# A change to a kernel

A Trainium2 kernel in Tile. Each change is traced through the code before it is run; then its result is given, and at the end why.

## The inputs

From the reference program:

~~~python
D_MODEL = 2048
BATCH = 1
SEQ = 256
DEPTH = 1
PLE_DIM = 256
MIX_W = D_MODEL
HGRN_W = MIX_W // 2
CONV_W = MIX_W - HGRN_W
HGRN_HEAD_DIM = 128
HGRN_HEADS = HGRN_W // HGRN_HEAD_DIM
HGRN_CHUNK = 64
CONV_K = 3
CONV_GROUPS = 8
D_FF = 5632
EPS = 1e-6
MIX_IN = 4 * HGRN_W + 3 * CONV_W
SPLITS = [HGRN_W, 2 * HGRN_W, 3 * HGRN_W, 4 * HGRN_W,
          4 * HGRN_W + CONV_W, 4 * HGRN_W + 2 * CONV_W]
kernel_name = "hymba_hgrn2_shortconv_macaron"
_first_inputs = setup_inputs
_narrow_inputs = setup_inputs
~~~

The reference program's inputs, by name, type and shape:

~~~text
x: float32 [1, 256, 2048]
p: float32 [1, 1, 256, 256]
norm_ffn1: float32 [1, 2048]
ffn1_gate: float32 [1, 2048, 5632]
ffn1_up: float32 [1, 2048, 5632]
ffn1_down: float32 [1, 5632, 2048]
norm_mix: float32 [1, 2048]
w_in: float32 [1, 2048, 7168]
conv_w: float32 [1, 3, 1024]
hgrn_lb_logits: float32 [2, 1024]
hgrn_norm: float32 [1, 128]
conv_norm: float32 [1, 1024]
w_out: float32 [1, 2048, 2048]
norm_ffn2: float32 [1, 2048]
ffn2_gate: float32 [1, 2048, 5632]
ffn2_up: float32 [1, 2048, 5632]
ffn2_down: float32 [1, 5632, 2048]
norm_ple: float32 [1, 2048]
w_ple: float32 [1, 256, 2048]
w_ple_gate: float32 [1, 2048, 2048]
norm_final: float32 [2048]
~~~

## The kernel

This version passes the check below.

~~~python
from contextlib import ExitStack
import concourse.bass as bass
import concourse.tile as tile
from concourse import mybir
from concourse._compat import with_exitstack
F32 = mybir.dt.float32
F32R = mybir.dt.float32r
I32 = mybir.dt.int32
AF = mybir.ActivationFunctionType
ALU = mybir.AluOpType
PSUM = bass.MemoryType.PSUM
P = 128
T = 256
T2 = 2 * T
NB = 16
NF = 44
NH = 8
EPS = 1e-6
MAGIC = float(0x5F3759DF)
STAGES = (2, 8, 32)
HW = 2 * NH
NM = 64 + 192 * len(STAGES)
C_FFN1, C_MIX, C_FFN2, C_PLE, C_FIN = 0, 16, 32, 48, 64
C_HN, C_CN, C_CW, C_LB, C_SEL, C_ID = 80, 81, 89, 113, 129, 139
NCST = C_ID + P
RAW_BUFS = 3
LOAD_AHEAD = 3
SPLIT_AHEAD = 2
class Step:
    def __init__(self, src, nk, mm, epi=None):
        self.src, self.nk, self.mm, self.epi = src, nk, mm, epi
        self.hooks = []
        self.before = self.after = None
@with_exitstack
def kernel_body(
    ctx: ExitStack, tc: tile.TileContext,
    xT, pT, cst_d, masks_d, w_first, w1g, w1u, w1d, w_in, w_i, w_out, w2g, w2u, w2d, w_pe, w_pg, out,
):
    nc = tc.nc
    V, A, TE = nc.vector, nc.scalar, nc.tensor
    const = ctx.enter_context(tc.tile_pool(name="const", bufs=1))
    wpool = ctx.enter_context(tc.tile_pool(name="wpool", bufs=4))
    tmp = ctx.enter_context(tc.tile_pool(name="tmp", bufs=2))
    psum = ctx.enter_context(tc.tile_pool(name="psum", bufs=8, space=PSUM))
    hT = const.tile([P, NB, T], F32, name="hT")
    xs = const.tile([P, NB, T2], F32R, name="xs")
    cst = const.tile([P, NCST], F32, name="cst")
    ones = const.tile([P, P], F32, name="ones")
    ones_r = const.tile([P, P], F32R, name="ones_r")
    sel = const.tile([P, 2 * P], F32R, name="sel")
    acc = const.tile([P, T], F32, name="acc")
    rb = const.tile([P, T], F32, name="rb")
    rt = const.tile([P, 2], F32, name="rt")
    lb = const.tile([P, NH], F32, name="lb")
    oml = const.tile([P, NH], F32, name="oml")
    ident = cst[:, C_ID:C_ID + P]
    def tt(shape=(P, T), dtype=F32, tag="t", bufs=6):
        return tmp.tile(list(shape), dtype, tag=tag, name=tag, bufs=bufs)
    def new_raw(s):
        s.raw = wpool.tile([P, NB, P], F32, tag="raw", name="raw", bufs=RAW_BUFS)
    def new_parts(s):
        s.half = s.nk // 2
        s.parts = [tuple(wpool.tile([P, NB // 2, P], F32R, tag=t, name=t) for t in ("hi", "lo"))
                   for _ in range(2)]
    def load_piece(s, a, b):
        nc.sync.dma_start(s.raw[:, a:b, :], s.src[:, a:b, :])
    def split_piece(s, a, b):
        hi, lo = s.parts[a // s.half]
        r, sl = s.raw[:, a:b, :], slice(a % s.half, a % s.half + b - a)
        A.activation(hi[:, sl, :], r, AF.Copy)
        V.tensor_tensor(lo[:, sl, :], r, hi[:, sl, :].bitcast(F32), ALU.subtract)
    def load(s, n=1):
        new_raw(s)
        for i in range(n):
            load_piece(s, i * s.nk // n, (i + 1) * s.nk // n)
    def split(s):
        new_parts(s)
        for k0 in (0, s.half):
            split_piece(s, k0, k0 + s.half)
    def product(hi, lo, m, ps, first, last):
        if not first:
            TE.matmul(ps[:, T:], lo, m[:, :T], start=False, stop=False)
        TE.matmul(ps, hi, m, start=first, stop=last)
        if first:
            TE.matmul(ps[:, T:], lo, m[:, :T], start=False, stop=False)
    def product_one(hi, lo, m, ps, first, last):
        TE.matmul(ps[:, :T], lo, m[:, :T], start=first, stop=False)
        TE.matmul(ps[:, :T], hi, m[:, T:], start=False, stop=False)
        TE.matmul(ps[:, :T], hi, m[:, :T], start=False, stop=last)
    def weights(s, k):
        hi, lo = s.parts[k // s.half]
        return hi[:, k % s.half, :], lo[:, k % s.half, :]
    def products(s, ps, rhs, start=True, stop=True, ks=None, one=False):
        ks = range(s.nk) if ks is None else ks
        f = product_one if one else product
        for i, k in enumerate(ks):
            f(*weights(s, k), rhs(k), ps, start and i == 0, stop and i == len(ks) - 1)
    def new_ps():
        return psum.tile([P, T2], F32, tag="ps", name="ps")
    def halves(ps):
        t = tt()
        A.activation(t, ps[:, T:], AF.Copy)
        V.tensor_tensor(t, ps[:, :T], t, ALU.add)
        return t
    def scaled(ps, dst=None):
        t = halves(ps)
        dst = t if dst is None else dst
        V.tensor_tensor(dst, t, rb, ALU.mult)
        return dst
    def sig(src):
        s = tt(tag="s", bufs=3)
        A.activation(s, src, AF.Sigmoid)
        return s
    def two(dst, src):
        A.activation(dst[:, :T], src, AF.Copy)
        V.tensor_tensor(dst[:, T:], src, dst[:, :T].bitcast(F32), ALU.subtract)
    def two_scaled(dst, src, col):
        A.activation(dst[:, :T], src, AF.Copy, scale=col)
        V.scalar_tensor_tensor(dst[:, T:], src, col, dst[:, :T].bitcast(F32), ALU.mult, ALU.subtract)
    def rsqrt(dst, v):
        V.tensor_scalar(dst.bitcast(I32), v.bitcast(I32), -0.5, MAGIC, ALU.mult, ALU.add)
        for _ in range(3):
            t = tt(shape=dst.shape)
            V.scalar_tensor_tensor(t, v, -0.5, dst, ALU.mult, ALU.mult)
            V.tensor_tensor(t, t, dst, ALU.mult)
            V.scalar_tensor_tensor(dst, t, 1.5, dst, ALU.add, ALU.mult)
    def square_sum(j):
        if j == 0:
            A.activation(acc, hT[:, 0, :], AF.Square)
        else:
            t = tt()
            A.activation(t, hT[:, j, :], AF.Square)
            V.tensor_tensor(acc, acc, t, ALU.add)
    def prep(j, c_gain):
        two_scaled(xs[:, j, :], hT[:, j, :], cst[:, c_gain + j:c_gain + j + 1])
    def row_scale():
        ps = new_ps()
        TE.matmul(ps[:, :T], ones, acc, start=True, stop=True)
        v = tt()
        V.tensor_scalar(v, ps[:, :T], 1.0 / (NB * P), EPS, ALU.mult, ALU.add)
        rsqrt(rb, v)
    def token_sum(ps, src, i, first, last):
        TE.matmul(ps[i][:, 0:1], src[:, i * P:(i + 1) * P], ones[:, 0:1], start=first, stop=last)
    def token_scale(ps):
        v = tt(shape=(P, 2), tag="v2", bufs=1)
        for i in range(2):
            V.tensor_scalar(v[:, i:i + 1], ps[i][:, 0:1], 1.0 / (NB * P), EPS, ALU.mult, ALU.add)
        rsqrt(rt, v)
    def residual(ps, j, c, c_gain, one=False):
        if one:
            V.scalar_tensor_tensor(hT[:, j, :], ps[:, :T], c, hT[:, j, :], ALU.mult, ALU.add)
            prep(j, c_gain)
            square_sum(j)
            return
        t = tt()
        A.activation(t, ps[:, T:], AF.Copy, scale=c)
        V.tensor_tensor(t, hT[:, j, :], t, ALU.add)
        V.scalar_tensor_tensor(hT[:, j, :], ps[:, :T], c, t, ALU.mult, ALU.add)
        prep(j, c_gain)
        square_sum(j)
    steps = []
    def at(i, f):
        steps[i].hooks.append(f)
    def add(*a, **k):
        steps.append(Step(*a, **k))
        return len(steps) - 1
    st = {}
    def gemm_in(epi, one=False):
        def mm(s):
            s.ps = new_ps()
            products(s, s.ps, lambda k: xs[:, k, :], one=one)
        return mm, (lambda s: epi(s.ps))
    def ffn(wg, wu, wd, c_next):
        def g_epi(ps):
            g = scaled(ps)
            s = sig(g)
            V.tensor_tensor(g, g, s, ALU.mult)
            st["g"] = g
        def u_epi(f):
            def epi(ps):
                u = scaled(ps)
                V.tensor_tensor(u, u, st["g"], ALU.mult)
                two(st["hid"][:, f, :], u)
            return epi
        i0 = len(steps)
        for f in range(NF):
            add(wg[f], NB, *gemm_in(g_epi))
            add(wu[f], NB, *gemm_in(u_epi(f)))
        def open_hid(s):
            st["pool"] = ExitStack()
            pool = st["pool"].enter_context(tc.tile_pool(name="hidp", bufs=1))
            st["hid"] = pool.tile([P, NF, T2], F32R, name="hid")
        def close_hid(s):
            st["pool"].close()
        steps[i0].before = open_hid
        for j in range(NB):
            for ci, (k0, n) in enumerate(((0, 16), (16, 16), (32, 12))):
                def mm(s, ci=ci, k0=k0, j=j):
                    if ci == 0:
                        st["d"] = new_ps()
                    products(s, st["d"], lambda k: st["hid"][:, k0 + k, :], start=ci == 0, stop=ci == 2,
                             one=j == NB - 1)
                epi = (lambda s, j=j: residual(st["d"], j, 0.5, c_next, j == NB - 1)) if ci == 2 else None
                add(wd[j][:, k0:k0 + n, :], n, mm, epi)
        steps[-1].after = close_hid
        return i0
    def mixer():
        i0 = len(steps)
        m = {}
        def open_mix(s):
            st["pool"] = ExitStack()
            m1 = st["pool"].enter_context(tc.tile_pool(name="mix1", bufs=1))
            m["Y"] = m1.tile([P, NH, T], F32, name="Y")
            m["Q"] = m1.tile([P, NH, T], F32, name="Q")
            m["masks"] = m1.tile([P, NM], F32, name="masks")
            m["m1"] = m1
            m["ub"] = [m1.tile([P, T + 2], F32, name=f"ub{i}") for i in range(2)]
            nc.sync.dma_start(m["masks"], masks_d)
            for u in m["ub"]:
                nc.gpsimd.memset(u[:, 0:2], 0.0)
            st["hg"] = ExitStack()
            m2 = st["hg"].enter_context(tc.tile_pool(name="mix2", bufs=1))
            m["K"] = m2.tile([P, NH, T], F32, name="K")
            m["f"] = m2.tile([P, NH * T], F32, name="f")
            m["t12"] = m2.tile([P, NH * T // 8], F32, name="t12")
            m["tot"] = [m2.tile([P, NH * T // n], F32, name=f"tot{n}") for n in (*STAGES, P)]
            m["V"] = m2.tile([P, 2, NH, P], F32, name="V")
            m["S"] = m2.tile([P, NH, 3, P], F32, name="S")
            m["M"] = m2.tile([P, HW, 192], F32, name="M")
            nc.gpsimd.memset(m["S"], 0.0)
        def close_hgrn():
            st["hg"].close()
            st["outp"] = ExitStack()
            m3 = st["outp"].enter_context(tc.tile_pool(name="mix3", bufs=1))
            m["out"] = m3.tile([P, NB, T2], F32R, name="mixout")
        def i_mm(kc):
            def mm(s):
                if kc == 0:
                    st["iv"] = new_ps(), new_ps()
                for k in range(4):
                    hi, lo = (t[:, 4 * (k % 2):4 * (k % 2) + 4, :].rearrange("p a c -> p (a c)")
                              for t in s.parts[k // 2])
                    for w, ps in enumerate(st["iv"]):
                        x = xs[:, 4 * kc + k, :]
                        x_hi, x_lo = x[:, w * P:(w + 1) * P], x[:, T + w * P:T + (w + 1) * P]
                        TE.matmul(ps, x_lo, hi, start=kc == 0 and k == 0, stop=False)
                        TE.matmul(ps, x_hi, lo, start=False, stop=False)
                        TE.matmul(ps, x_hi, hi, start=False, stop=kc == 3 and k == 3)
            return mm
        def i_epi(h0):
            for w, ps in enumerate(st["iv"]):
                A.activation(m["V"][:, w, h0:h0 + 4, :].rearrange("p h v -> p (h v)"), ps, AF.Copy,
                             scale=rt[:, w:w + 1])
        def q_of(h):
            return m["M"][:, 2 * h:2 * h + 2, :P]
        def windows(a):
            return a.rearrange("p (w t) -> p w t", w=2)
        def q_epi(h):
            def epi(ps):
                z = scaled(ps)
                V.tensor_tensor(q_of(h), windows(z), windows(sig(z)), ALU.mult)
            return epi
        def f_epi(h):
            def epi(ps):
                z = scaled(ps)
                s = sig(z)
                f = m["f"][:, h * T:(h + 1) * T]
                V.tensor_scalar(f, s, oml[:, h:h + 1], lb[:, h:h + 1], ALU.mult, ALU.add)
                A.activation(m["K"][:, h, :], f, AF.Copy, scale=-1.0, bias=1.0)
                V.tensor_tensor(windows(m["Q"][:, h, :]), q_of(h), windows(f), ALU.mult)
            return epi
        def pairs(a):
            return a.rearrange("p (b two) -> p b two", two=2)
        def base_moving():
            q = pairs(m["Q"].rearrange("p h t -> p (h t)"))
            A.activation(m["M"][:, :, P:], q[:, :, 1].rearrange("p (w b) -> p w b", w=HW), AF.Copy)
        def base_scores(h):
            ps = new_ps().rearrange("p (w t) -> p w t", w=2)
            for w in range(2):
                TE.matmul(ps[:, w, :192], m["K"][:, h, w * P:(w + 1) * P], m["M"][:, 2 * h + w, :],
                          start=True, stop=True)
            V.copy_predicated(m["S"][:, h, 0::2, :],
                              ident.bitcast(I32).unsqueeze(1).broadcast_to([P, 2, P]), ps[:, :, :P])
            V.copy_predicated(m["S"][:, h, 0::2, 1::2],
                              m["masks"][:, :64].bitcast(I32).unsqueeze(1).broadcast_to([P, 2, 64]),
                              ps[:, :, P:192])
        def base_update():
            f = pairs(m["f"])
            q = pairs(m["Q"].rearrange("p h t -> p (h t)"))
            k = pairs(m["K"].rearrange("p h t -> p (h t)"))
            V.tensor_tensor(q[:, :, 1], q[:, :, 1], f[:, :, 0], ALU.mult)
            V.tensor_tensor(m["tot"][0], f[:, :, 0], f[:, :, 1], ALU.mult)
            V.tensor_tensor(k[:, :, 0], k[:, :, 0], f[:, :, 1], ALU.mult)
        def fours(a, L):
            return a.rearrange("p h t -> p (h t)").rearrange("p (b j l) -> p b j l", j=4, l=L)
        def stage_moving(si):
            L = STAGES[si]
            n, nb = NH * T // (4 * L), P // (4 * L)
            t = m["tot"][si].rearrange("p (b j) -> p b j", j=4)
            t12 = m["t12"][:, :n]
            q = m["Q"].rearrange("p h (w t) -> p (h w) t", w=2).rearrange("p w (b j l) -> p w b j l", j=4, l=L)
            M = m["M"]
            A.activation(M[:, :, :96].rearrange("p w (b l) -> p w b l", b=nb),
                         q[:, :, :, 1:4, :].rearrange("p w b j l -> p w b (j l)"), AF.Copy)
            V.tensor_tensor(t12, t[:, :, 1], t[:, :, 2], ALU.mult)
            V.tensor_tensor(M[:, :, 160:].rearrange("p w (b l) -> p w b l", b=nb), q[:, :, :, 3, :],
                            t12.rearrange("p (w b) -> p w b", w=HW).unsqueeze(3).broadcast_to([P, HW, nb, L]),
                            ALU.mult)
            d2 = M[:, :, 96:160].rearrange("p w (b j l) -> p w b j l", b=nb, j=2)
            tw = m["tot"][si].rearrange("p (w b j) -> p w b j", w=HW, j=4)
            for j in range(2):
                V.tensor_tensor(d2[:, :, :, j, :], q[:, :, :, 2 + j, :],
                                tw[:, :, :, 1 + j:2 + j].broadcast_to([P, HW, nb, L]), ALU.mult)
        def stage_factors(si):
            n = NH * T // (4 * STAGES[si])
            t = m["tot"][si].rearrange("p (b j) -> p b j", j=4)
            t12 = m["t12"][:, :n]
            F = m["f"][:, :6 * n].rearrange("p (b j) -> p b j", j=6)
            A.activation(F[:, :, 0::5], t[:, :, 0::3], AF.Copy)
            V.tensor_tensor(F[:, :, 1::3], t[:, :, 0::2], t[:, :, 1::2], ALU.mult)
            V.tensor_tensor(F[:, :, 2:4], t[:, :, 0::3], t12.unsqueeze(2).broadcast_to([P, n, 2]), ALU.mult)
            V.tensor_tensor(m["tot"][si + 1], F[:, :, 1], F[:, :, 4], ALU.mult)
        def stage_scores(si, h):
            L = STAGES[si]
            nb = P // (4 * L)
            ps = new_ps().rearrange("p (w t) -> p w t", w=2)
            for w in range(2):
                TE.matmul(ps[:, w, :192], m["K"][:, h, w * P:(w + 1) * P], m["M"][:, 2 * h + w, :],
                          start=True, stop=True)
            c = 0
            for d in (1, 2, 3):
                n = 32 * (4 - d)
                dst = m["S"][:, h, 0::2, :].rearrange("p w (b l) -> p w b l", b=nb)[:, :, :, d * L:]
                msk = m["masks"][:, 64 + 192 * si + c:64 + 192 * si + c + n].bitcast(I32)
                V.copy_predicated(
                    dst, msk.rearrange("p (b l) -> p b l", b=nb).unsqueeze(1).broadcast_to([P, 2, nb, n // nb]),
                    ps[:, :, c:c + n].rearrange("p w (b l) -> p w b l", b=nb))
                c += n
        def stage_update(si, which):
            L = STAGES[si]
            n = NH * T // (4 * L)
            F = m["f"][:, :6 * n].rearrange("p (b j) -> p b j", j=6)
            a = fours(m[which], L)
            a = a[:, :, 1:4, :] if which == "Q" else a[:, :, 0:3, :]
            F = F[:, :, 0:3] if which == "Q" else F[:, :, 3:6]
            V.tensor_tensor(a, a, F.unsqueeze(3).broadcast_to([P, n, 3, L]), ALU.mult)
        def cross():
            for h0 in range(0, NH, 4):
                ps = new_ps().rearrange("p (h t) -> p h t", h=4)
                for h in range(4):
                    TE.matmul(ps[:, h, :], m["K"][:, h0 + h, :P], m["Q"][:, h0 + h, P:],
                              start=True, stop=True)
                A.activation(m["S"][:, h0:h0 + 4, 1, :], ps, AF.Copy)
        def pv(h0):
            ps = new_ps().rearrange("p (h t) -> p h t", h=2)
            for i in range(2):
                h = h0 + i
                TE.matmul(ps[:, i, :], m["V"][:, 0, h, :], m["S"][:, h, 0:2, :], start=True, stop=False)
                TE.matmul(ps[:, i, P:], m["V"][:, 1, h, :], m["S"][:, h, 2, :], start=False, stop=True)
            A.activation(m["Q"][:, h0:h0 + 2, :], ps, AF.Copy)
        def sq_parts(src):
            sq = tt()
            A.activation(sq, src, AF.Square)
            d = m["m1"].tile([P, T2], F32R, tag="sq", name="sq", bufs=2)
            two(d, sq)
            return d
        def stat(key, g, d, first, last):
            if first:
                st[key] = new_ps()
            e = sel[:, P - g:2 * P - g]
            TE.matmul(st[key][:, :T], e, d[:, :T], start=first, stop=False)
            TE.matmul(st[key][:, :T], e, d[:, T:], start=False, stop=last)
        def stat_done(key):
            v = tt()
            V.tensor_scalar(v, st[key][:, :T], 1.0 / P, EPS, ALU.mult, ALU.add)
            r = tt()
            rsqrt(r, v)
            rs = st["rs", key] = m["m1"].tile([P, T], F32R, tag="rs", name="rs", bufs=2)
            A.activation(rs, r, AF.Copy)
            V.tensor_scalar(r, r, cst[:, C_SEL + 9:C_SEL + 10], None, ALU.mult)
            V.scalar_tensor_tensor(rs, rs.bitcast(F32), cst[:, C_SEL + 8:C_SEL + 9], r, ALU.mult, ALU.add)
        def norm_rows(key, g):
            d = m["m1"].tile([P, T], F32R, tag="nr", name="nr", bufs=4)
            A.activation(d, st["rs", key].bitcast(F32), AF.Copy, scale=cst[:, C_SEL + g:C_SEL + g + 1])
            st["nr" + key, g] = d
        def norm(key, g, t):
            ps = new_ps()
            TE.matmul(ps[:, :T], ones_r, st["nr" + key, g], start=True, stop=True)
            V.tensor_tensor(t, ps[:, :T], t, ALU.mult)
        def c_epi(ps):
            st["c"] = scaled(ps)
        def v_epi(c):
            def epi(ps):
                u = m["ub"][c % 2]
                t = halves(ps)
                V.tensor_tensor(t, t, st["c"], ALU.mult)
                V.tensor_tensor(u[:, 2:], t, rb, ALU.mult)
                y = m["Y"][:, c, :]
                w = [cst[:, C_CW + j * NH + c:C_CW + j * NH + c + 1] for j in range(3)]
                V.tensor_scalar(y, u[:, 0:T], w[0], None, ALU.mult)
                V.scalar_tensor_tensor(y, u[:, 1:T + 1], w[1], y, ALU.mult, ALU.add)
                V.scalar_tensor_tensor(y, u[:, 2:T + 2], w[2], y, ALU.mult, ALU.add)
            return epi
        def b_epi(c):
            def epi(ps):
                t = scaled(ps)
                y = m["Y"][:, c, :]
                V.tensor_tensor(y, y, t, ALU.mult)
                st["sqy", c] = sq_parts(y)
            return epi
        def g_epi(h):
            def epi(ps):
                z = scaled(ps)
                s = sig(z)
                V.scalar_tensor_tensor(z, z, cst[:, C_HN:C_HN + 1], s, ALU.mult, ALU.mult)
                V.tensor_tensor(z, z, m["Q"][:, h, :], ALU.mult)
                two(m["out"][:, h, :], z)
            return epi
        for h0 in (0, 4):
            for kc in range(4):
                add(w_i[h0 + kc], NB, i_mm(kc), (lambda s, h0=h0: i_epi(h0)) if kc == 3 else None)
        for h in range(NH):
            add(w_in[h], NB, *gemm_in(q_epi(h)))
            add(w_in[NH + h], NB, *gemm_in(f_epi(h)))
        c0 = len(steps)
        for c in range(NH):
            add(w_in[5 * NH + c], NB, *gemm_in(c_epi))
            add(w_in[6 * NH + c], NB, *gemm_in(v_epi(c)))
            add(w_in[4 * NH + c], NB, *gemm_in(b_epi(c)))
        g0 = len(steps)
        for h in range(NH):
            add(w_in[3 * NH + h], NB, *gemm_in(g_epi(h)))
        steps[i0].before = open_mix
        def rt_hook():
            ps = new_ps(), new_ps()
            for i in range(2):
                token_sum(ps, acc, i, True, True)
            token_scale(ps)
        at(i0, rt_hook)
        at(c0, base_moving)
        for h in range(NH):
            at(c0 + 1 + h // 4, lambda h=h: base_scores(h))
        at(c0 + 2, base_update)
        k = c0 + 3
        for si in range(len(STAGES)):
            at(k, lambda si=si: stage_moving(si))
            if si:
                at(k, lambda si=si: stage_update(si - 1, "K"))
            at(k, lambda si=si: stage_factors(si))
            for h in range(NH):
                at(k + 1 + h // 4, lambda si=si, h=h: stage_scores(si, h))
            at(k + 1, lambda si=si: stage_update(si, "Q"))
            k += 3
        at(k - 1, lambda: stage_update(len(STAGES) - 1, "K"))
        at(k, cross)
        for h0 in range(0, NH, 2):
            def pv2(h0=h0):
                pv(h0)
                for h in (h0, h0 + 1):
                    st["sqo", h] = sq_parts(m["Q"][:, h, :])
            def stats2(h0=h0):
                for h in (h0, h0 + 1):
                    stat("o", h, st["sqo", h], h == 0, h == NH - 1)
            at(k + 1 + h0 // 2, pv2)
            at(k + 3 + h0 // 2, stats2)
        k += 6
        at(k, close_hgrn)
        at(k, lambda: stat_done("o"))
        for h in range(NH):
            at(k + 2 + h // 2, lambda h=h: norm_rows("o", h))
            at(k + 3 + h // 2, lambda h=h: norm("o", h, m["Q"][:, h, :]))
        assert k + 3 < g0
        def conv_out(key, c):
            y = m["Y"][:, c, :]
            norm(key, c, y)
            two_scaled(m["out"][:, NH + c, :], y, cst[:, C_CN + c:C_CN + c + 1])
        for c in range(NH):
            key = "y0" if c < 4 else "y1"
            at(c0 + 3 * c + 4, lambda c=c, key=key: stat(key, c, st["sqy", c], c % 4 == 0, c % 4 == 3))
            if c < 4:
                at(k + 1 + c, lambda c=c: norm_rows("y0", c))
                at(k + 2 + c, lambda c=c: conv_out("y0", c))
            else:
                at(g0 + 3 + c // 6, lambda c=c: norm_rows("y1", c))
                at(g0 + 4 + c // 6, lambda c=c: conv_out("y1", c))
        at(k - 2, lambda: stat_done("y0"))
        at(g0 + 1, lambda: stat_done("y1"))
        order = [*range(8, 16), *range(8)]
        for j in range(NB):
            def mm(s, j=j):
                s.ps = new_ps()
                products(s, s.ps, lambda k: m["out"][:, k, :], ks=order, one=j == NB - 1)
            add(w_out[j], NB, mm, lambda s, j=j: residual(s.ps, j, 1.0, C_FFN2, j == NB - 1))
        def close_mix(s):
            st["outp"].close()
            st["pool"].close()
        steps[-1].after = close_mix
        return i0
    def ple():
        i0 = len(steps)
        m = st["ple"] = {}
        def open_ple(s):
            st["pool"] = ExitStack()
            p1 = m["pool"] = st["pool"].enter_context(tc.tile_pool(name="ple1", bufs=1))
            m["p"] = p1.tile([P, 2, T], F32, name="p")
            m["px"] = p1.tile([P, 2, T2], F32R, name="px")
            m["w"] = p1.tile([P, NB, 2 * P], F32, name="wpe")
            m["pe"] = p1.tile([P, NB, T], F32, name="pe")
            m["hg"] = p1.tile([P, NB, T], F32, name="hg")
            nc.sync.dma_start(m["p"], pT)
            for j in (0, 8):
                nc.sync.dma_start(m["w"][:, j:j + 8, :], w_pe[:, j:j + 8, :])
        def p_parts():
            for k in range(2):
                two(m["px"][:, k, :], m["p"][:, k, :])
        def pe_parts(j):
            hi = m["pool"].tile([P, 2, 2 * P], F32R, tag="pwh", name="pwh", bufs=2)
            lo = m["pool"].tile([P, 2, 2 * P], F32R, tag="pwl", name="pwl", bufs=2)
            w = m["w"][:, j:j + 2, :]
            A.activation(hi, w, AF.Copy)
            V.tensor_tensor(lo, w, hi.bitcast(F32), ALU.subtract)
            st["pw", j] = hi, lo
        def pe_mm(j):
            hi, lo = st["pw", j - j % 2]
            ps = new_ps()
            for k in range(2):
                sl = slice(k * P, (k + 1) * P)
                product(hi[:, j % 2, sl], lo[:, j % 2, sl], m["px"][:, k, :], ps, k == 0, k == 1)
            t = tt()
            A.activation(t, ps[:, T:], AF.Copy)
            V.tensor_tensor(m["pe"][:, j, :], ps[:, :T], t, ALU.add)
        def gate_epi(j):
            def epi(ps):
                s = st["s", j] = m["pool"].tile([P, T], F32, tag="sg", name="sg", bufs=4)
                if j < NB - 1:
                    A.activation(s, scaled(ps), AF.Sigmoid)
                    return
                token_sums_first()
                z, sq, h, pe = tt(), tt(), hT[:, j, :], m["pe"][:, j, :]
                for i in range(2):
                    a = slice(i * P, (i + 1) * P)
                    V.tensor_tensor(z[:, a], ps[:, a], rb[:, a], ALU.mult)
                    A.activation(s[:, a], z[:, a], AF.Sigmoid)
                for i in range(2):
                    a = slice(i * P, (i + 1) * P)
                    V.tensor_tensor(s[:, a], s[:, a], pe[:, a], ALU.mult)
                    V.tensor_tensor(h[:, a], h[:, a], s[:, a], ALU.add)
                    A.activation(sq[:, a], h[:, a], AF.Square)
                    token_sum(st["ts"], sq, i, False, True)
                A.activation(m["hg"][:, j, :], h, AF.Copy, scale=cst[:, C_FIN + j:C_FIN + j + 1])
            return epi
        def token_sums_first():
            st["ts"] = new_ps(), new_ps()
            for i in range(2):
                token_sum(st["ts"], acc, i, True, False)
        def gated(j):
            s, h = st["s", j], hT[:, j, :]
            V.tensor_tensor(s, s, m["pe"][:, j, :], ALU.mult)
            V.tensor_tensor(h, h, s, ALU.add)
            square_sum(j)
            A.activation(m["hg"][:, j, :], h, AF.Copy, scale=cst[:, C_FIN + j:C_FIN + j + 1])
        for j in range(NB):
            add(w_pg[j], NB, *gemm_in(gate_epi(j), one=j == NB - 1))
        at(i0, p_parts)
        for j in range(0, NB, 2):
            at(i0 + 1 + j // 2, lambda j=j: pe_parts(j))
            for d in range(2):
                at(i0 + 2 + j // 2, lambda j=j + d: pe_mm(j))
        for j in range(NB - 1):
            at(i0 + max(j, 2 + j // 2), lambda j=j: gated(j))
        steps[i0].before = open_ple
        return i0
    i_f1 = ffn(w1g, w1u, w1d, C_MIX)
    i_mix = mixer()
    i_f2 = ffn(w2g, w2u, w2d, C_PLE)
    i_ple = ple()
    scale_at = {i_f1 + 4, i_mix, i_f2, i_ple}
    late = []
    nc.sync.dma_start(cst, cst_d)
    for i in range(2):
        steps[i].src = w_first[i]
        new_raw(steps[i])
        new_parts(steps[i])
    pieces = [(k, k + 2) for k in range(0, NB, 2)]
    for a, b in pieces:
        nc.sync.dma_start(hT[:, a:b, :], xT[:, a:b, :])
        load_piece(steps[a // 8], 2 * (a % 8), 2 * (a % 8) + 4)
    load(steps[2], 2)
    V.memset(ones, 1.0)
    A.activation(ones_r, ones, AF.Copy)
    selz = tt(shape=(P, T))
    V.memset(selz, 0.0)
    V.memset(selz[:, P:P + 1], 1.0)
    V.memset(selz[:, P + NH:P + NH + 1], 1.0)
    A.activation(sel, selz, AF.Copy)
    for i in range(2):
        steps[i].ps = new_ps()
    with tc.manual_schedule():
        for a, b in pieces:
            s = steps[a // 8]
            for j in range(a, b):
                prep(j, C_FFN1)
            split_piece(s, 2 * (a % 8), 2 * (a % 8) + 4)
            for k in range(a, b):
                for i in range(2):
                    product(*weights(s, 2 * (k % 8) + i), xs[:, k, :], steps[i].ps, k == 0, k == NB - 1)
        split(steps[2])
        load(steps[3])
        split(steps[3])
        sums = acc, rb
        for j in range(NB):
            sq = sums[j] if j < 2 else tt()
            A.activation(sq, hT[:, j, :], AF.Square)
            if j >= 2:
                V.tensor_tensor(sums[j % 2], sums[j % 2], sq, ALU.add)
        V.tensor_tensor(acc, acc, rb, ALU.add)
    def prologue():
        mx, e0, e1 = (tt(shape=(P, NH), tag="lbt", bufs=3) for _ in range(3))
        l0, l1 = cst[:, C_LB:C_LB + NH], cst[:, C_LB + NH:C_LB + 2 * NH]
        V.tensor_tensor(mx, l0, l1, ALU.max)
        V.tensor_tensor(e0, l0, mx, ALU.subtract)
        V.tensor_tensor(e1, l1, mx, ALU.subtract)
        A.activation(e0, e0, AF.Exp)
        A.activation(e1, e1, AF.Exp)
        V.tensor_tensor(e1, e0, e1, ALU.add)
        V.reciprocal(e1, e1)
        V.tensor_tensor(lb, e0, e1, ALU.mult)
        V.tensor_scalar(oml, lb, -1.0, 1.0, ALU.mult, ALU.add)
    n = len(steps)
    for i, s in enumerate(steps):
        if 0 < i < n - LOAD_AHEAD:
            load(steps[i + LOAD_AHEAD])
        if 1 < i < n - SPLIT_AHEAD:
            split(steps[i + SPLIT_AHEAD])
        if s.before:
            s.before(s)
        if i > 1:
            s.mm(s)
        if i == 0:
            prologue()
        if i in scale_at:
            row_scale()
            while late:
                late.pop(0)()
        if i < 4:
            late.append(lambda s=s: s.epi(s))
        elif s.epi:
            s.epi(s)
        for f in s.hooks:
            f()
        if s.after:
            s.after(s)
    m = st["ple"]
    ps = st["ts"]
    token_scale(ps)
    dg = tt()
    for i in range(2):
        V.tensor_scalar(dg[:, i * P:(i + 1) * P], ident, rt[:, i:i + 1], None, ALU.mult)
    ps = new_ps()
    TE.matmul(ps[:, :T], ones, dg, start=True, stop=True)
    for a, b in ((0, 1), (1, 3), (3, 6), (6, 9), (9, 12), (12, 16)):
        o = m["hg"][:, a:b, :]
        V.tensor_tensor(o, o, ps[:, :T].unsqueeze(1).broadcast_to([P, b - a, T]), ALU.mult)
        nc.sync.dma_start(out[:, a:b, :], o)
    st["pool"].close()
def kernel(**inputs):
    import numpy as np
    import concourse.bacc as bacc
    from concourse.bass_utils import run_bass_kernel_spmd
    a = {k: np.asarray(v) for k, v in inputs.items()}
    def cols(w):
        k, n = w.shape
        return np.ascontiguousarray(w.reshape(k // P, P, n // P, P).transpose(2, 1, 0, 3))
    def vec(v):
        return v.reshape(-1, P).T
    s = np.arange(P)
    masks = [s[:, None] == 2 * np.arange(64)[None, :]]
    for L in STAGES:
        for d in (1, 2, 3):
            t = s[s % (4 * L) >= d * L]
            masks.append((s // L)[:, None] == (t // L - d)[None, :])
    masks = np.concatenate(masks, 1).astype(np.float32)
    row, g = np.arange(P)[:, None], np.arange(NH)[None, :]
    pick = np.concatenate([(row == g) | (row == NH + g), row < NH, row >= NH], 1).astype(np.float32)
    pick[:, NH] -= pick[:, NH + 1]
    cst = np.concatenate(
        [vec(a["norm_ffn1"][0]), vec(a["norm_mix"][0]), vec(a["norm_ffn2"][0]), vec(a["norm_ple"][0]),
         vec(a["norm_final"]), vec(a["hgrn_norm"][0]), vec(a["conv_norm"][0]),
         vec(a["conv_w"][0].reshape(-1)), vec(a["hgrn_lb_logits"].reshape(-1)), pick,
         np.eye(P, dtype=np.float32)], axis=1)
    w_pe = cols(a["w_ple"][0]).reshape(NB, P, 2 * P).transpose(1, 0, 2)
    w_first = np.stack([a[k][0][:, :P].reshape(2, 8, P, P) for k in ("ffn1_gate", "ffn1_up")], 3)
    w_first = w_first.transpose(0, 2, 1, 3, 4).reshape(2, P, NB, P)
    w_i = a["w_in"][0][:, 2 * NH * P:3 * NH * P].reshape(4, 4, P, 2, 4 * P).transpose(3, 0, 2, 1, 4)
    arrays = {
        "xT": a["x"][0].T.reshape(NB, P, T).transpose(1, 0, 2),
        "pT": a["p"][0, 0].T.reshape(2, P, T).transpose(1, 0, 2),
        "cst": cst, "masks": masks,
        "w_first": w_first,
        "w1g": cols(a["ffn1_gate"][0]), "w1u": cols(a["ffn1_up"][0]), "w1d": cols(a["ffn1_down"][0]),
        "w_in": cols(a["w_in"][0]), "w_i": w_i.reshape(8, P, NB, P), "w_out": cols(a["w_out"][0]),
        "w2g": cols(a["ffn2_gate"][0]), "w2u": cols(a["ffn2_up"][0]), "w2d": cols(a["ffn2_down"][0]),
        "w_pe": w_pe, "w_pg": cols(a["w_ple_gate"][0]),
    }
    arrays = {k: np.ascontiguousarray(v) for k, v in arrays.items()}
    nc = bacc.Bacc("TRN2", target_bir_lowering=False, num_devices=1)
    args = [nc.dram_tensor(k, v.shape, mybir.dt.from_np(v.dtype), kind="ExternalInput").ap()
            for k, v in arrays.items()]
    args.append(nc.dram_tensor("out_0_dram", (P, NB, T), F32, kind="ExternalOutput").ap())
    with tile.TileContext(nc) as tc:
        kernel_body(tc, *args)
    r = run_bass_kernel_spmd(nc, [arrays], core_ids=[0])
    got = r.results[0]["out_0_dram"]
    return np.ascontiguousarray(got.transpose(1, 0, 2).reshape(NB * P, T).T).reshape(1, T, NB * P)
~~~

## The check

Each version is built for the chip and then run in the instruction-level simulator with its race detector on. The run must end, and the outputs must be finite and agree with the reference within bounds. A version can fail by a data race, a semaphore race, a deadlock, NaN or inf, wrong values, a read of memory that it has not written, or a refusal by the build. The simulator fills memory that was never written with NaN and refuses most reads of bytes that still belong to an earlier tile. Tile gives a tile its slot at its first write; tiles of one tag take their slots in the order in which the code first writes them, while other ready work may be reordered; a deadlock over slots is found when the kernel is built. The race detector takes semaphore waits and drains, with what follows from them, as order. Queue order serves between TensorE's matmuls and transposes, except in the row-tile case below; on another engine it does not order a compute instruction's write after an earlier compute instruction's read, whatever the distance. It also counts as data races, when nothing orders them, two engines on one PSUM bank and 32-partition quadrant, reads included; two matmuls from different row tiles of one tiling mode into one bank and quadrant; and two Pool instructions in which different Q7 cores both read or both write the same 16 partitions, the cores being counted from each operand's start partition. A wait on an engine's compute instruction covers its earlier compute instructions. Most reads of SBUF or PSUM bytes last written under another tensor's name are refused, padding included.

## Change 1, to the kernel above

~~~diff
--- before.py
+++ after.py
@@ -23,6 +23,9 @@
 C_FFN1, C_MIX, C_FFN2, C_PLE, C_FIN = 0, 16, 32, 48, 64
 C_HN, C_CN, C_CW, C_LB, C_SEL, C_ID = 80, 81, 89, 113, 129, 139
 NCST = C_ID + P
+CHUNKS = ((8, 0), (12, 4), (12, 4), (12, 4))
+NS = 4
+NK2 = NB // 2
 RAW_BUFS = 3
 LOAD_AHEAD = 3
 SPLIT_AHEAD = 2
@@ -30,18 +33,19 @@
     def __init__(self, src, nk, mm, epi=None):
         self.src, self.nk, self.mm, self.epi = src, nk, mm, epi
         self.hooks = []
-        self.before = self.after = None
+        self.before = self.after = self.ld = self.sp = None
 @with_exitstack
 def kernel_body(
     ctx: ExitStack, tc: tile.TileContext,
-    xT, pT, cst_d, masks_d, w_first, w1g, w1u, w1d, w_in, w_i, w_out, w2g, w2u, w2d, w_pe, w_pg, out,
+    xT, pT, cst_d, masks_d, w_first, w1g, w1u, w1s, w1d, w_in, w_i, w_out, w2g, w2u, w2s, w2d, w_pe, w_pg, out,
 ):
     nc = tc.nc
     V, A, TE = nc.vector, nc.scalar, nc.tensor
     const = ctx.enter_context(tc.tile_pool(name="const", bufs=1))
     wpool = ctx.enter_context(tc.tile_pool(name="wpool", bufs=4))
     tmp = ctx.enter_context(tc.tile_pool(name="tmp", bufs=2))
-    psum = ctx.enter_context(tc.tile_pool(name="psum", bufs=8, space=PSUM))
+    psum = ctx.enter_context(tc.tile_pool(name="psum", bufs=1, space=PSUM))
+    dram = ctx.enter_context(tc.tile_pool(name="dram", bufs=1, space=bass.MemoryType.DRAM))
     hT = const.tile([P, NB, T], F32, name="hT")
     xs = const.tile([P, NB, T2], F32R, name="xs")
     cst = const.tile([P, NCST], F32, name="cst")
@@ -51,6 +55,7 @@
     acc = const.tile([P, T], F32, name="acc")
     rb = const.tile([P, T], F32, name="rb")
     rt = const.tile([P, 2], F32, name="rt")
+    rho = const.tile([P, P], F32, name="rho")
     lb = const.tile([P, NH], F32, name="lb")
     oml = const.tile([P, NH], F32, name="oml")
     ident = cst[:, C_ID:C_ID + P]
@@ -59,9 +64,9 @@
     def new_raw(s):
         s.raw = wpool.tile([P, NB, P], F32, tag="raw", name="raw", bufs=RAW_BUFS)
     def new_parts(s):
-        s.half = s.nk // 2
+        s.half = s.nk // 2 if s.nk > 8 else s.nk
         s.parts = [tuple(wpool.tile([P, NB // 2, P], F32R, tag=t, name=t) for t in ("hi", "lo"))
-                   for _ in range(2)]
+                   for _ in range(s.nk // s.half)]
     def load_piece(s, a, b):
         nc.sync.dma_start(s.raw[:, a:b, :], s.src[:, a:b, :])
     def split_piece(s, a, b):
@@ -70,12 +75,18 @@
         A.activation(hi[:, sl, :], r, AF.Copy)
         V.tensor_tensor(lo[:, sl, :], r, hi[:, sl, :].bitcast(F32), ALU.subtract)
     def load(s, n=1):
+        if s.ld:
+            return s.ld(s)
+        if s.src is None:
+            return
         new_raw(s)
         for i in range(n):
             load_piece(s, i * s.nk // n, (i + 1) * s.nk // n)
     def split(s):
+        if s.sp:
+            return s.sp(s)
         new_parts(s)
-        for k0 in (0, s.half):
+        for k0 in range(0, s.nk, s.half):
             split_piece(s, k0, k0 + s.half)
     def product(hi, lo, m, ps, first, last):
         if not first:
@@ -95,8 +106,12 @@
         f = product_one if one else product
         for i, k in enumerate(ks):
             f(*weights(s, k), rhs(k), ps, start and i == 0, stop and i == len(ks) - 1)
+    banks = {"free": list(range(8)), "n": 0}
+    def bank(b):
+        return psum.tile([P, T2], F32, tag=f"b{b}", name="ps", bufs=1)
     def new_ps():
-        return psum.tile([P, T2], F32, tag="ps", name="ps")
+        banks["n"] += 1
+        return bank(banks["free"][banks["n"] % len(banks["free"])])
     def halves(ps):
         t = tt()
         A.activation(t, ps[:, T:], AF.Copy)
@@ -146,16 +161,18 @@
         for i in range(2):
             V.tensor_scalar(v[:, i:i + 1], ps[i][:, 0:1], 1.0 / (NB * P), EPS, ALU.mult, ALU.add)
         rsqrt(rt, v)
+    def partial(ps, j, c):
+        t = tt()
+        A.activation(t, ps[:, T:], AF.Copy, scale=c)
+        V.tensor_tensor(t, hT[:, j, :], t, ALU.add)
+        V.scalar_tensor_tensor(hT[:, j, :], ps[:, :T], c, t, ALU.mult, ALU.add)
     def residual(ps, j, c, c_gain, one=False):
         if one:
             V.scalar_tensor_tensor(hT[:, j, :], ps[:, :T], c, hT[:, j, :], ALU.mult, ALU.add)
             prep(j, c_gain)
             square_sum(j)
             return
-        t = tt()
-        A.activation(t, ps[:, T:], AF.Copy, scale=c)
-        V.tensor_tensor(t, hT[:, j, :], t, ALU.add)
-        V.scalar_tensor_tensor(hT[:, j, :], ps[:, :T], c, t, ALU.mult, ALU.add)
+        partial(ps, j, c)
         prep(j, c_gain)
         square_sum(j)
     steps = []
@@ -170,38 +187,184 @@
             s.ps = new_ps()
             products(s, s.ps, lambda k: xs[:, k, :], one=one)
         return mm, (lambda s: epi(s.ps))
-    def ffn(wg, wu, wd, c_next):
+    FA, FB = ("P1", "P2", "P6"), ("P5", "P3", "P7", "P4")
+    FORMS = {"P4": 0, "P5": 1, "P6": 2, "P7": 3, "P3": 4}
+    def rows():
+        ps = new_ps(), new_ps()
+        for i in range(2):
+            token_sum(ps, acc, i, True, True)
+        token_scale(ps)
+        V.reciprocal(rho, rb[:, :P])
+        V.tensor_tensor(rho, rb[:, P:], rho, ALU.mult)
+    def forms(kp, c_gain, sd):
+        pool = st["spool"]
+        a = pool.tile([P, 5, P], F32, tag="ec", name="fa", bufs=2)
+        f = pool.tile([P, 5, P], F32, tag="ey", name="ff", bufs=2)
+        x = pool.tile([P, 2, 5, P], F32R, tag="xf", name="xf", bufs=2)
+        for i in range(2):
+            j = 2 * kp + i
+            A.activation(a[:, 2 * i:2 * i + 2, :].rearrange("p a t -> p (a t)"), hT[:, j, :], AF.Copy,
+                         scale=cst[:, c_gain + j:c_gain + j + 1])
+        a11, a21, a12 = a[:, 0, :], a[:, 1, :], a[:, 2, :]
+        V.tensor_tensor(a21, a21, rho, ALU.mult)
+        V.tensor_tensor(f[:, 0, :], a[:, 3, :], rho, ALU.mult)
+        V.tensor_tensor(f[:, 1, :], a21, f[:, 0, :], ALU.subtract)
+        V.tensor_tensor(f[:, 2, :], f[:, 1, :], a11, ALU.subtract)
+        V.tensor_tensor(f[:, 3, :], a11, a21, ALU.subtract)
+        V.tensor_tensor(f[:, 4, :], a12, f[:, 2, :], ALU.add)
+        A.activation(x[:, 0], f, AF.Copy)
+        V.tensor_tensor(x[:, 1], f, x[:, 0].bitcast(F32), ALU.subtract)
+        nc.gpsimd.dma_start(sd[:, kp, :], x.rearrange("p a f t -> p (a f t)").bitcast(F32))
+    def seven(ws, sd, finish):
+        res, g = [], {}
+        def stationary(kp, p):
+            if p in ("P1", "P2"):
+                x = xs[:, 2 * kp + (p == "P2"), :]
+                return x[:, :P], x[:, T:T + P]
+            i = FORMS[p]
+            x = g["xf", kp].bitcast(F32R)
+            return x[:, i * P:(i + 1) * P], x[:, (5 + i) * P:(6 + i) * P]
+        def mm(kp, names, key):
+            def f(s):
+                if kp == 0 and key == "a":
+                    banks["free"] = [7]
+                    for b, p in enumerate(("P1", "P2", "P6", "P5", "P3", "P7", "P4")):
+                        g[p] = bank(b)
+                hi, lo = g[key, kp]
+                for i, p in enumerate(names):
+                    x_hi, x_lo = stationary(kp, p)
+                    TE.matmul(g[p], x_lo, hi[:, i, :], start=kp == 0, stop=False)
+                    TE.matmul(g[p], x_hi, hi[:, i, :], start=False, stop=False)
+                    TE.matmul(g[p], x_hi, lo[:, i, :], start=False, stop=kp == NK2 - 1)
+            return f
+        def ld(kp):
+            def f(s):
+                pool = st["spool"]
+                r = g["raw", kp] = pool.tile([P, 4, T2], F32, tag="sraw", name="sraw", bufs=1)
+                nc.sync.dma_start(r, ws[kp])
+                x = g["xf", kp] = pool.tile([P, 10 * P], F32, tag="xf", name="xf", bufs=2)
+                nc.sync.dma_start(x, sd[:, kp, :])
+            return f
+        def pieces(hi, lo, todo):
+            for sl, src in todo:
+                A.activation(hi[:, sl, :], src, AF.Copy)
+                V.tensor_tensor(lo[:, sl, :], src, hi[:, sl, :].bitcast(F32), ALU.subtract)
+        def sp_a(kp):
+            def f(s):
+                pool, r = st["spool"], g["raw", kp]
+                t = g["t", kp] = pool.tile([P, 3, T2], F32, tag="st", name="st", bufs=1)
+                hi, lo = g["a", kp] = tuple(pool.tile([P, 3, T2], F32R, tag="a" + n, name="a" + n, bufs=1)
+                                            for n in ("hi", "lo"))
+                pieces(hi, lo, [(slice(0, 2), r[:, 0:2, :])])
+                V.tensor_tensor(t[:, 0:2, :], r[:, 0:3:2, :], r[:, 3:4, :].broadcast_to([P, 2, T2]), ALU.add)
+                V.tensor_tensor(t[:, 2, :], t[:, 0, :], r[:, 2, :], ALU.add)
+                V.tensor_tensor(r[:, 3, :], t[:, 2, :], r[:, 1, :], ALU.add)
+                pieces(hi, lo, [(2, t[:, 2, :])])
+            return f
+        def sp_b(kp):
+            def f(s):
+                pool, r, t = st["spool"], g["raw", kp], g["t", kp]
+                hi, lo = g["b", kp] = tuple(pool.tile([P, 4, T2], F32R, tag="b" + n, name="b" + n, bufs=1)
+                                            for n in ("hi", "lo"))
+                pieces(hi, lo, [(slice(0, 3, 2), t[:, 0:2, :]), (slice(1, 4, 2), r[:, 2:4, :])])
+            return f
+        def epi(s):
+            banks["free"] = [7, *range(7)]
+            pool = st["spool"]
+            def e(tag, bufs=2):
+                return pool.tile([P, 5 * P], F32, tag=tag, name=tag, bufs=bufs)[:, :T2]
+            def silu_mul(c, u):
+                y = e("ey")
+                A.activation(y, c, AF.Sigmoid, scale=rt[:, 0:1])
+                V.scalar_tensor_tensor(c, c, rt[:, 0:1], y, ALU.mult, ALU.mult)
+                V.scalar_tensor_tensor(c, u, rt[:, 0:1], c, ALU.mult, ALU.mult)
+            a, c0, v = e("ea", 1), e("ec"), e("ey")
+            A.activation(a, g["P1"], AF.Copy)
+            V.tensor_tensor(c0, g["P2"], a, ALU.add)
+            V.tensor_tensor(a, g["P6"], a, ALU.add)
+            V.tensor_tensor(v, g["P5"], a, ALU.subtract)
+            V.tensor_tensor(v, g["P3"], v, ALU.add)
+            silu_mul(c0, v)
+            V.tensor_tensor(a, g["P7"], a, ALU.add)
+            c1 = e("ec")
+            V.tensor_tensor(c1, g["P4"], a, ALU.add)
+            V.tensor_tensor(a, g["P5"], a, ALU.subtract)
+            silu_mul(c1, a)
+            finish(c0, c1)
+        for kp in range(NK2):
+            for key, names, sp in (("a", FA, sp_a), ("b", FB, sp_b)):
+                s = Step(None, 0, mm(kp, names, key), epi if key == "b" and kp == NK2 - 1 else None)
+                s.sp = sp(kp)
+                s.ld = ld(kp) if key == "a" else None
+                res.append(s)
+        return res
+    def ffn(wg, wu, wsd, wd, c_gain, c_next, name):
+        sd = dram.tile([P, NK2, 10 * P], F32, name="forms" + name)
         def g_epi(ps):
             g = scaled(ps)
             s = sig(g)
             V.tensor_tensor(g, g, s, ALU.mult)
             st["g"] = g
-        def u_epi(f):
+        def u_epi(k):
             def epi(ps):
                 u = scaled(ps)
                 V.tensor_tensor(u, u, st["g"], ALU.mult)
-                two(st["hid"][:, f, :], u)
+                two(st["hid"][:, k, :], u)
             return epi
+        def turn(k0, c):
+            for k in range(0, NS, 2):
+                ps = new_ps()
+                for i in range(2):
+                    for w in range(2):
+                        o = i * T + w * P
+                        TE.transpose(ps[:, o:o + P], c[w][:, (k + i) * P:(k + i + 1) * P], ident)
+                d = st["hid"][:, k0 + k:k0 + k + 2, :]
+                p = ps.rearrange("p (k t) -> p k t", k=2)
+                A.activation(d[:, :, :T], p, AF.Copy)
+                V.tensor_tensor(d[:, :, T:], p, d[:, :, :T].bitcast(F32), ALU.subtract)
         i0 = len(steps)
-        for f in range(NF):
-            add(wg[f], NB, *gemm_in(g_epi))
-            add(wu[f], NB, *gemm_in(u_epi(f)))
+        f0 = ng = 0
+        for ci, (nf, ns) in enumerate(CHUNKS):
+            last = ci == len(CHUNKS) - 1
+            std = []
+            for k in range(ns, nf):
+                std.append(Step(wg[f0 + k], NB, *gemm_in(g_epi)))
+                std.append(Step(wu[f0 + k], NB, *gemm_in(u_epi(k))))
+            if ns:
+                got = []
+                h = seven(wsd[ng], sd, lambda *c, got=got: got.extend(c))
+                ng += 1
+                seq, std = [*h[:2]], std
+                for x in h[2:]:
+                    seq += [std.pop(0), x]
+                seq += std
+                seq[-1].hooks.append(lambda got=got: turn(0, got))
+                steps.extend(seq)
+            else:
+                steps.extend(std)
+            order = [*range(ns, nf), *range(ns)]
+            for j in range(NB):
+                one = last and j == NB - 1
+                def mm(s, j=j, order=order, one=one):
+                    s.ps = new_ps()
+                    products(s, s.ps, lambda k: st["hid"][:, k, :], ks=order, one=one)
+                def epi(s, j=j, last=last, one=one):
+                    if last:
+                        residual(s.ps, j, 0.5, c_next, one)
+                    else:
+                        partial(s.ps, j, 0.5)
+                add(wd[j][:, f0:f0 + nf, :], nf, mm, epi)
+            f0 += nf
+        at(i0 + 5, rows)
+        for kp in range(NK2):
+            at(i0 + 6 + kp, lambda kp=kp: forms(kp, c_gain, sd))
         def open_hid(s):
             st["pool"] = ExitStack()
-            pool = st["pool"].enter_context(tc.tile_pool(name="hidp", bufs=1))
-            st["hid"] = pool.tile([P, NF, T2], F32R, name="hid")
+            pool = st["spool"] = st["pool"].enter_context(tc.tile_pool(name="hidp", bufs=1))
+            st["hid"] = pool.tile([P, max(n for n, _ in CHUNKS), T2], F32R, name="hid")
         def close_hid(s):
             st["pool"].close()
         steps[i0].before = open_hid
-        for j in range(NB):
-            for ci, (k0, n) in enumerate(((0, 16), (16, 16), (32, 12))):
-                def mm(s, ci=ci, k0=k0, j=j):
-                    if ci == 0:
-                        st["d"] = new_ps()
-                    products(s, st["d"], lambda k: st["hid"][:, k0 + k, :], start=ci == 0, stop=ci == 2,
-                             one=j == NB - 1)
-                epi = (lambda s, j=j: residual(st["d"], j, 0.5, c_next, j == NB - 1)) if ci == 2 else None
-                add(wd[j][:, k0:k0 + n, :], n, mm, epi)
         steps[-1].after = close_hid
         return i0
     def mixer():
@@ -570,9 +733,9 @@
             at(i0 + max(j, 2 + j // 2), lambda j=j: gated(j))
         steps[i0].before = open_ple
         return i0
-    i_f1 = ffn(w1g, w1u, w1d, C_MIX)
+    i_f1 = ffn(w1g, w1u, w1s, w1d, C_FFN1, C_MIX, "1")
     i_mix = mixer()
-    i_f2 = ffn(w2g, w2u, w2d, C_PLE)
+    i_f2 = ffn(w2g, w2u, w2s, w2d, C_FFN2, C_PLE, "2")
     i_ple = ple()
     scale_at = {i_f1 + 4, i_mix, i_f2, i_ple}
     late = []
@@ -688,6 +851,14 @@
          vec(a["norm_final"]), vec(a["hgrn_norm"][0]), vec(a["conv_norm"][0]),
          vec(a["conv_w"][0].reshape(-1)), vec(a["hgrn_lb_logits"].reshape(-1)), pick,
          np.eye(P, dtype=np.float32)], axis=1)
+    def sevens(gate, up):
+        res, f0 = [], 0
+        for nf, ns in CHUNKS:
+            if ns:
+                g, u = (w[:, f0 * P:(f0 + NS) * P].reshape(NK2, 2, P, NS * P) for w in (gate, up))
+                res.append(np.stack([g[:, 0], g[:, 1], u[:, 1], u[:, 0]], 2))
+            f0 += nf
+        return np.stack(res)
     w_pe = cols(a["w_ple"][0]).reshape(NB, P, 2 * P).transpose(1, 0, 2)
     w_first = np.stack([a[k][0][:, :P].reshape(2, 8, P, P) for k in ("ffn1_gate", "ffn1_up")], 3)
     w_first = w_first.transpose(0, 2, 1, 3, 4).reshape(2, P, NB, P)
@@ -697,9 +868,9 @@
         "pT": a["p"][0, 0].T.reshape(2, P, T).transpose(1, 0, 2),
         "cst": cst, "masks": masks,
         "w_first": w_first,
-        "w1g": cols(a["ffn1_gate"][0]), "w1u": cols(a["ffn1_up"][0]), "w1d": cols(a["ffn1_down"][0]),
+        "w1g": cols(a["ffn1_gate"][0]), "w1u": cols(a["ffn1_up"][0]), "w1s": sevens(a["ffn1_gate"][0], a["ffn1_up"][0]), "w1d": cols(a["ffn1_down"][0]),
         "w_in": cols(a["w_in"][0]), "w_i": w_i.reshape(8, P, NB, P), "w_out": cols(a["w_out"][0]),
-        "w2g": cols(a["ffn2_gate"][0]), "w2u": cols(a["ffn2_up"][0]), "w2d": cols(a["ffn2_down"][0]),
+        "w2g": cols(a["ffn2_gate"][0]), "w2u": cols(a["ffn2_up"][0]), "w2s": sevens(a["ffn2_gate"][0], a["ffn2_up"][0]), "w2d": cols(a["ffn2_down"][0]),
         "w_pe": w_pe, "w_pg": cols(a["w_ple_gate"][0]),
     }
     arrays = {k: np.ascontiguousarray(v) for k, v in arrays.items()}
~~~

### Trace

1. The diff, hunk by hunk.
 - Constants: `CHUNKS` (44 blocks, 12 by the new path), `NS`, `NK2`.
 - `Step` gains `ld`/`sp`; `load`/`split` dispatch on them; `new_parts` handles nk = 8.
 - The PSUM pool goes from one tag with `bufs=8` to eight tags `b0`..`b7` with `bufs=1`, rotated by `new_ps`.
 - A DRAM pool and `rho` [P,128] are added; `partial` is factored out of `residual`.
 - `rows`, `forms`, `seven` are new, with tags `sraw`, `st`, `ahi/alo`, `bhi/blo`, `xf`, `ec`, `ey`, `ea`.
 - `ffn` is chunked and has `turn`; `hid` shrinks to 12 blocks.
 - The host gets `sevens`, `w1s`, `w2s`.

2. Space in SBUF, since the big pool is refilled. Const: hT 16384, xs 32768, cst 1088, ones and ones_r 1024, sel 1024, acc and rb 2048, rho 512, three small tiles 96: 54944. wpool: raw 24576, hi/lo 32768. tmp: 6144 + 3072 + 128 = 9344. hidp: hid 24576, sraw 8192, st 6144, a-parts 12288, b-parts 16384, xf 10240, ec 5120, ey 5120, ea 2560: 90624. Total 212256, against 208 KiB = 212992 (the Trainium skill's SBUF page gives about 208 KiB usable). It fits by a few hundred bytes.

3. Are the seven products right? Stack order gives r0=B11 (gate), r1=B21, r2=B22 (up), r3=B12. `t0`=B11+B12, `t1`=B22+B12, `t2`=B11+B12+B22, and r3 becomes t2+B21. Forms are f0=A22, f1=A21-A22, f2=f1-A11, f3=A11-A21, f4=A12+f2. This is Winograd's scheme with the second inner index and the up column negated: C11=P1+P2, C21=P1+P6+P7+P4, C12=P5+P3-(P1+P6), C22=P5-(P1+P6+P7). `epi` computes exactly these. The slots of `FB` match: 0=P5 (t0), 1=P3 (r2), 2=P7 (t1), 3=P4 (r3). The second half's tokens carry `rho` = rb1/rb0, so scaling by `rt[:,0:1]` is correct. The algebra closes.

4. Are the inputs of `forms` fresh? It runs at i0+6..i0+13. Chunk 0 has 16 gate/up steps, so the first `partial` on hT is at i0+16. `rows` at i0+5 follows `row_scale` at i0+4 (FFN 1) or i0 (FFN 2). Every f slice is written before `x[:, 0]` reads f; `a[:,4]` is never read. The first `sd` load is at i0+29, after the stores.

5. Slots with `bufs=1` in `seven`. Local positions: a0=0, b0=1, a_k=4k-1, b_k=4k+1. Load is 3 ahead, split 2 ahead. The a1 load is at trip 0, after sp_b(0) at trip -1. sp_a(1) at trip 1 follows mm a0 at 0; sp_b(1) at trip 3 follows mm b0 at 1. Middle: a4 (15) loads at 12, sp_b(3) at 11. Last: a7 (27) loads at 24, sp_b(6) at 23. xf with two slots: a2 at trip 4 reuses a0's, last read at trip 1. No circular wait here.

6. Banks in `seven`: the first a-step opens banks 0..6 and leaves `free=[7]`; the interleaved steps use bank 7 one after another, each drained by its own epilogue. `epi` restores eight banks. Closed.

7. Rotation elsewhere. With one tag and eight slots, a long-lived tile held one slot while other tiles used seven. Now `banks["free"][banks["n"] % len(banks["free"])]` returns to the same bank on the eighth call regardless. Question: which tile outlives eight calls? The `iv` pair sees only two more calls from `rt_hook` before its epilogue. In the mixer, `stat` opens `st["y0"]` at c0+4, as `at(c0 + 3 * c + 4, ...)` with c=0, and keeps it through c=3 at c0+13 and `stat_done("y0")`.

8. Count of calls after that allocation, the last hook of c0+4 (the scores hooks were appended before it). c0+5: gemm 1, `stage_scores(0, 4..7)` 2-5. c0+6: gemm 6; its stage hooks take no bank. c0+7: gemm 7, then `stage_scores(1, 0)` is call 8. So `stage_scores(1,0)` gets y0's bank, and its first matmul must wait until y0 is released.

9. Does y0's release need that work? Its gemms up to c0+11 are calls 1, 6, 7, 12, 17, 18, 23, none a multiple of 8, so convolution sums may go ahead out of order. The release also needs the last reader, `V.tensor_scalar(v, st[key][:, :T], ...)` in `stat_done`, at k-2. The trips: k=c0+3, three stages make c0+12, `k += 6` gives c0+18, so c0+16. There `v = tt()` is a tile of tag `t`.

10. What is first written earlier under tag `t`? `pv2` for h0=0 runs at c0+13 and calls `sq_parts(m["Q"][:, h, :])`, whose `sq = tt()` is written by a Square of Q[0]. That Q[0] is written by `pv(0)`, whose matmul reads `m["S"][:, 0, 0:2, :]`. S[0] is written by the `copy_predicated` of `stage_scores(1,0)`, which follows its blocked matmul.

11. The ring: `stage_scores(1,0)` waits for the release of y0; that waits for `stat_done("y0")`; its `v` may be first written only after the `sq` of head 0, same tag; that waits for `pv(0)`; that waits for `stage_scores(1,0)`. Reordering other ready work cannot break it, since tag order and data dependence fix every edge. Also, `sq` with two slots puts head 0's tile in front of later convolution ones.

12. Other new operands. `turn` transposes fp32 through PSUM with `ident`; four 128-column outputs fill one 2 KiB bank, with nothing accumulating. The Pool queue only issues the store, float32 on both sides. The matmul reading a DMA-written F32 tile through `bitcast(F32R)` is a builder matter that the printed lines do not decide.

13. Weighing: algebra, space and the new pool's slots hold. The ring of steps 8 to 11 follows from fixed bank rotation and does not depend on timing; a slot deadlock is met when the kernel is built, before any value is computed. The forecast is a deadlock in the mixer, with a builder refusal of the bitcast operand a lesser possibility.

Verdict before the run: it deadlocks (chance of passing: 6 in 100).

### Result

The version deadlocked.

~~~text
DeadlockException: Deadlock detected!
Tile ps_8755 (needed by I-8756, InstMatmult from kernel.py::491) is waiting for a slot of tag 'b1' of pool 'psum' (bufs=1); all of that tag's slots are held by ps_8567.
Tile hi_9133 (needed by I-9137, InstActivation from kernel.py::75) is waiting for a slot of tag 'hi' (without tag= or offset=, a tile's tag is its name) of pool 'wpool' (bufs=4); all of that tag's slots are held by hi_8918, hi_8920, hi_9074, hi_9076.
Tile raw_9269 (needed by I-9270, InstDMACopy from kernel.py::71) is waiting for a slot of tag 'raw' (without tag= or offset=, a tile's tag is its name) of pool 'wpool' (bufs=3); all of that tag's slots are held by raw_9072, raw_9131, raw_9200.
If the tiles on a line above must be live at the same time, raise bufs= for their tag or give some of them another tag.
  line 881, in kernel: with tile.TileContext(nc) as tc:
~~~

## Trying a fix

Steps 7 to 11 found this. Line 491 is the matmul of `stage_scores`: ps_8755 waits for `b1`, held by ps_8567, likely `st["y0"]`. The `hi` and `raw` lines are backlog. A repair must keep a bank out of the rotation from the first `stat` to `stat_done`, for "o", "y0" and "y1" alike.

~~~diff
--- before.py
+++ after.py
@@ -107,10 +107,11 @@
         for i, k in enumerate(ks):
             f(*weights(s, k), rhs(k), ps, start and i == 0, stop and i == len(ks) - 1)
-    banks = {"free": list(range(8)), "n": 0}
+    banks = {"free": list(range(8))}
     def bank(b):
         return psum.tile([P, T2], F32, tag=f"b{b}", name="ps", bufs=1)
     def new_ps():
-        banks["n"] += 1
-        return bank(banks["free"][banks["n"] % len(banks["free"])])
+        b = banks["free"].pop(0)
+        banks["free"].append(b)
+        return bank(b)
     def halves(ps):
         t = tt()
@@ -531,4 +532,5 @@
             if first:
                 st[key] = new_ps()
+                st["bank", key] = banks["free"].pop()
             e = sel[:, P - g:2 * P - g]
             TE.matmul(st[key][:, :T], e, d[:, :T], start=first, stop=False)
@@ -537,4 +539,5 @@
             v = tt()
             V.tensor_scalar(v, st[key][:, :T], 1.0 / P, EPS, ALU.mult, ALU.add)
+            banks["free"].append(st.pop(("bank", key)))
             r = tt()
             rsqrt(r, v)
~~~

A statistics bank returns to the queue only after its last reader is written, so no later PSUM tile waits on a reader that the code writes after it. At most three banks are held, at c0+16, which leaves five; all eight are back before the second FFN. SBUF totals are unchanged. The main remaining risk was hidden so far: a refusal of the DMA-written `xf` read through `bitcast(F32R)`, or a race or a wrong value in the new path. Chance of passing: 70 in 100.

The patched version passed the check.

The run confirms that holding the statistics banks ends the deadlock, and that the `xf` read through `bitcast(F32R)` is accepted; it was not made on a chip. It tests the queue and the holds together. The patch cures the fault and keeps the seven products. It gives up up to three rotating banks. "A repair must keep a bank out" is too strong: one tag of eight slots, as in the passing kernel, avoids this ring too. `iv` and `st["ts"]` remain unheld, safe by their short counts.

## Why change 1 failed

By the check's text, tiles of one tag are first written in code order, so a tile in a one-slot tag must not wait on a reader that is itself behind that tile. In the passing kernel `bufs=8` on the one tag `"ps"` protected these lines: the other seven slots turned over while y0 held one.

On a chip. The build stops while the instructions are being ordered, so no program exists and nothing reaches a chip.

The trace in hindsight. The forecast was right. Step 8's count decided it, and steps 9 to 11 closed the ring through tag `t`. Recounted, step 7 is short by one: `row_scale` at `i_mix` also calls `new_ps` after the first `iv` pair is opened, so that pair sees three more calls, not two, still under eight. Step 9 leaves out a second route: c0+12's gemm is call 28, behind call 20, `stage_scores(2, 1)`. That one needs `stage_moving(2)`, which overwrites the `M` that the blocked `stage_scores(1, 0)` must still read; the `t` tile of c0+12's epilogue also precedes `v`. The message does not list tag `t`, so that edge remains likely rather than shown. The doubt in step 12 about the `bitcast(F32R)` stationary operand is settled: the patched version keeps those lines and passes. The space total of step 2 and the algebra of step 3 stand in it too.

To carry over. When a pool of several slots under one tag becomes a rotation over one-slot tags, find each tile that lives longer than one turn, count to the call that returns to its bank, and ask whether its release depends on that call.
